# A change to a kernel

A Trainium2 kernel in raw Bass. Each change is traced through the code before it is run; then its result is given, and at the end why.

## The inputs

From the reference program:

~~~python
D_MODEL = 1024
BATCH = 1
SEQ = 512
DEPTH = 1
DEC_BATCH = 1
DEC_SEQ = 64
PAST_LEN = 512
CHUNK = 64
N_META = 16
QBLOCK = 128
EPS = 1e-6
D_SSM = 2 * D_MODEL
SSM_HEAD_DIM = 64
SSM_HEADS = D_SSM // SSM_HEAD_DIM
SSM_GROUPS = 8
SSM_HPG = SSM_HEADS // SSM_GROUPS
D_STATE = 128
CONV_W = 4
D_CONV = D_SSM + 2 * SSM_GROUPS * D_STATE
ATTN_HEADS = 16
ATTN_HEAD_DIM = 64
D_ATTN = ATTN_HEADS * ATTN_HEAD_DIM
D_FF = 2816
OFF_XBC = D_SSM
OFF_DT = OFF_XBC + D_CONV
OFF_Q = OFF_DT + SSM_HEADS
OFF_K = OFF_Q + D_ATTN
OFF_V = OFF_K + D_ATTN
OFF_F = OFF_V + D_ATTN
OFF_GS = OFF_F + ATTN_HEADS
OFF_GA = OFF_GS + D_MODEL
D_IN_PROJ = OFF_GA + D_MODEL
kernel_name = 'fox_ssd_gated_hybrid_stream'
~~~

The reference program's inputs, by name, type and shape:

~~~text
x_prompt: float32 [1, 512, 1024]
x_sample: float32 [1, 64, 1024]
cache_k: float32 [1, 1, 512, 16, 64]
cache_v: float32 [1, 1, 512, 16, 64]
cache_logf: float32 [1, 1, 512, 16]
state_ssm: float32 [1, 1, 32, 64, 128]
state_conv: float32 [1, 1, 3, 4096]
meta_tokens: float32 [16, 1024]
norm_ffn1: float32 [1, 1024]
ffn1_w_in: float32 [1, 1024, 5632]
ffn1_w_out: float32 [1, 2816, 1024]
norm_mix: float32 [1, 1024]
w_in: float32 [1, 1024, 11312]
conv_w: float32 [1, 4, 4096]
conv_b: float32 [1, 4096]
dt_bias: float32 [1, 32]
a_log: float32 [1, 32]
d_skip: float32 [1, 32]
f_bias: float32 [1, 16]
ssm_norm: float32 [1, 2048]
w_br_ssm: float32 [1, 2048, 1024]
w_br_attn: float32 [1, 1024, 1024]
w_out: float32 [1, 1024, 1024]
norm_ffn2: float32 [1, 1024]
ffn2_w_in: float32 [1, 1024, 5632]
ffn2_w_out: float32 [1, 2816, 1024]
norm_final: float32 [1024]
~~~

## The kernel

This version passes the check below. Parts that the changes do not touch are left out, as marked.

~~~python
from contextlib import ExitStack, contextmanager
import concourse.bass as bass
from concourse import mybir
F32 = mybir.dt.float32
F32R = mybir.dt.float32r
BF16 = mybir.dt.bfloat16
ALU = mybir.AluOpType
ACT = mybir.ActivationFunctionType
AX = mybir.AxisListType
P = 128
D = 1024
SAMPLE = 64
META = 16
SEQ = 512
PROMPT = META + SEQ
TOK = SAMPLE + PROMPT
PAST = 512
KT = D // P
FF = 2816
HEADS = 16
HD = 64
SSM_HEADS = 32
GROUPS = 8
NSTATE = 128
D_SSM = 2048
D_CONV = 4096
OFF_XBC = D_SSM
OFF_DT = OFF_XBC + D_CONV
OFF_Q = OFF_DT + SSM_HEADS
OFF_K = OFF_Q + D
OFF_V = OFF_K + D
OFF_F = OFF_V + D
OFF_GS = OFF_F + HEADS
OFF_GA = OFF_GS + D
EPS = 1e-6
NEG = -1e30
LEAST = 3e38
SCALE = float(HD) ** -0.5
TILES = 5
ROWS = [128, 128, 128, 128, TOK - 512]
HALF = TOK // 2
BANK = 512
PC_CONVW, PC_CONVB, PC_NORM, PC_SSMN, PC_STATE, PC_END = 0, 128, 160, 192, 208, 304
NORM_FFN1, NORM_MIX, NORM_FFN2, NORM_FINAL = range(4)
CS_ = 3
CP_ = CS_ + SAMPLE + 3
CW = CP_ + PROMPT
CO = CW - 3
CHUNKS = [(0, 64), (64, 128), (128, 256), (256, 384), (384, 512), (512, TOK)]
THIRDS = [(0, 8), (8, 8), (16, 6)]
KEPT = [(0, SAMPLE), (SAMPLE + META, TOK)]
DENSE = TOK - META
DENSE_ROWS = [128, 128, 128, 128, DENSE - 512]
class Count:
    def __init__(self, start=0):
        self.n, self.i, self.per = start, None, 0
    def __call__(self, more=0):
        v = self.n + more
        return v if self.i is None or self.per == 0 else self.i * self.per + v
    def up(self, k=1):
        self.n += k
        return self()
@contextmanager
def looped(eng, iters, counts, pers):
    base = [c.n for c in counts]
    with eng.Fori(0, iters) as i:
        for c, p in zip(counts, pers):
            c.i, c.per = i, p
        yield i
        moved = [c.n - b for c, b in zip(counts, base)]
        assert moved == list(pers), (moved, list(pers))
    for c, b, p in zip(counts, base, pers):
        c.i, c.per, c.n = None, 0, b + p * iters
class Stream:
    def __init__(self):
        self.duo = Count()
        self.uses = [Count(), Count()]
        self.out = Count(KT)
        self.act = Count(KT)
        self.dve = Count()
    def all(self):
        return [self.duo, *self.uses, self.out, self.act, self.dve]
PRIMED = 2
MID = ["z", "x", "bc", "z", "x", "bc", "v", "q0", "q1", "k"]
DUOS = len(MID)
GATE_DUOS = 8
MID += ["gate"] * GATE_DUOS
MID_SLOT = [1, 0] * (len(MID) // 2)
OUTS = {"z": TILES, "v": TILES, "x": 2, "bc": 2, "q0": 1, "q1": 1, "k": 2, "gate": 2}
MID_OUTS = sum(OUTS[k] for k in MID[:DUOS])
GATE_OUTS = 2 * GATE_DUOS
OUT_AT = [sum(OUTS[k] for k in MID[:n]) for n in range(len(MID))]
MID_PER = [10, 5, 5, MID_OUTS, MID_OUTS, 0]
JOBS = 4 * TILES
STAGES = JOBS + 2
def pieces(duos, ahead=0):
    return [("lin", n, t, ahead, ()) for n in duos for t in range(OUTS[MID[n]])]
def flat(steps):
    for step in steps:
        if step[0] == "lin":
            yield from (inner for _, inner in step[4])
        yield step
QUARTERS = {1: [(0, 0), (0, 2), (0, 3), (0, 5)], 2: [(0, 2), (0, 5), (1, 0), (1, 2)], TILES: [(0, 2), (1, 2), (2, 2), (3, 2)]}
def with_splits(steps):
    out = []
    for step in steps:
        if step[0] == "lin":
            n, t = step[1:3]
            quarters = tuple((3 * k + 2, ("split", n, c, t)) for c, (at, k) in enumerate(QUARTERS[OUTS[MID[n]]]) if at == t)
            step = step[:4] + (tuple(sorted(quarters + step[4], key=lambda inner: inner[0])), )
        out.append(step)
    return out
def conv_steps(g, j, ahead, at):
    kinds = [("tap0",), ("tap", 1), ("tap", 2), ("tap", 3), ("tanh",), ("conv",)]
    return tuple((pos, (kind[0], g, j, ahead) + kind[1:]) for pos, kind in zip(at, kinds))
SPREAD = (8, 13, 19, None, None, None)
NEXT = (None, None, None, 1, 3, 7)
def some(steps):
    return tuple(step for step in steps if step[0] is not None)
def first_pieces(ahead, within=lambda n, t: ()):
    conv = {(1, 1): some(conv_steps(0, 0, ahead, SPREAD)),
            (2, 0): some(conv_steps(0, 0, ahead, NEXT) + conv_steps(0, 1, ahead, SPREAD)),
            (2, 1): some(conv_steps(0, 1, ahead, NEXT) + conv_steps(0, 2, ahead, SPREAD))}
    order = []
    for piece in pieces([0, 1, 2], ahead):
        n, t = piece[1:3]
        inner = tuple(sorted(within(n, t) + conv.get((n, t), ()), key=lambda x: x[0]))
        order.append(piece[:4] + (inner,))
    return with_splits(order)
def ssd_window(duos, g):
    before = {6: [("rows", 1, 0)] * (g == 0)}
# ... lines 132 to 148 left out
    for at, piece in enumerate(pieces(duos)):
# ... lines 150 to 163 left out
    at = [step[1:3] for step in order].index((0, 2))
# ... lines 165 to 167 left out
    for at, piece in enumerate(pieces(range(DUOS, DUOS + GATE_DUOS))):
# ... lines 169 to 187 left out
OPENING = {(0, 0): ((14, ("rsrow",)),),
# ... lines 189 to 195 left out
FIRST_STEPS = first_pieces(0, lambda n, t: OPENING.get((n, t), ()))
SSD_STEPS = ssd_window([3, 4, 5], 0) + ssd_window([6, 7, 8, 9], 1)
LOOP_STEPS = SSD_STEPS + heads_window()
LAST_STEPS = SSD_STEPS + gates_window()
def shared(n, c):
    return MID[n] == "q1" and c % 2 == 0
def split_cols(n):
    return P if n + 1 < DUOS and MID[n + 1] in ("q0", "q1") else 256
def lin_bank(n, t, first=False):
    if first and n == 0:
        return (3, 2, 0, 1, 0)[t]
    return 3 if n == t == 0 else 2 * ((OUT_AT[n] + t) % 2)
def freed(i, n, t):
    return i * MID_OUTS + (KT + 1 + OUT_AT[n] + t + 1)
def conv_in(i, g, j):
    return freed(i, 3 * g + 1 + j // 2, j % 2)
def conv_tile(i, g, j):
    return i * 4 + (2 * g + j) if j < 2 else i * 2 + (2 * KT + (j - 2) * GROUPS + g)
def job(n):
    return n // 5, (0, 4, 3, 2, 1)[n % 5]
def score_span(t):
    before = PAST if t == 0 else t * P - SAMPLE
    return before, before + ROWS[t]
def key_blocks(t):
    return TILES if t == 0 else t + 1
def fox_ssd_hybrid_kernel(nc, x_prompt, x_sample, cache_k, cache_v, cache_logf, state_ssm, state_conv,
# ... lines 222 to 227 left out
    with ctx:
        def sb(name, shape, dt=F32, scope=ctx):
            return scope.enter_context(nc.sbuf_tensor(name, shape, dt))
        def sem(name):
            return ctx.enter_context(nc.semaphore(name))
        h_spill = nc.dram_tensor("h_spill", [P, KT * TOK], F32).ap()
        oa_spill = nc.dram_tensor("oa_spill", [KT, P, TOK], F32).ap()
        os_spill = nc.dram_tensor("os_spill", [2 * KT, P, TOK], F32).ap()
        acs_rows = nc.dram_tensor("acs_rows", [SSM_HEADS, TOK], F32).ap()
        bias0_rows = nc.dram_tensor("bias0_rows", [HEADS, 2, PAST + P], F32).ap()
        biasp_rows = nc.dram_tensor("biasp_rows", [HEADS, PROMPT], F32).ap()
# ... lines 239 to 247 left out
        mask01 = sb("mask01", [P, 2, P])
        par = sb("par", [P, PC_END])
        parh = sb("parh", [P, PC_NORM])
        dsk = sb("dsk", [P, SSM_HEADS])
        tokt = sb("tokt", [P, TILES, P])
# ... lines 253 to 255 left out
        ps = ctx.enter_context(nc.psum_tensor("ps", [P, 8 * BANK], F32))
        passed, met = sem("passed"), sem("met")
        def bank(b, n, rows=P, at=0):
            return ps[0:rows, b * BANK + at:b * BANK + at + n]
        def halves(b, rows=P, half=HALF):
            return ps[0:rows, b * BANK:(b + 2) * BANK].rearrange("p (a n) -> p a n", a=2)[:, :, 0:half]
        def spare(b, half):
            return ps[:, b * BANK:(b + 4) * BANK].rearrange("p (a n) -> p a n", a=4)[:, :, half:half + half // 2]
        def in_quarters(ap):
            return ap.rearrange("p (a n) -> p a n", a=4)
        def in_halves(ap):
            return ap.rearrange("p (a n) -> p a n", a=2)
        FFN_BUFFERS = {"h": ([P, KT], F32), "xbh": ([P, KT], F32R), "xbl": ([P, KT], F32R),
                       "act": ([P], F32), "full": ([P, 2], F32), "rs": ([P], F32), "ss": ([P], F32)}
        def ffn_buffers(scope, tag, names, tok):
            return {n: sb(n + tag, FFN_BUFFERS[n][0] + [tok], FFN_BUFFERS[n][1], scope) for n in names}
# ... lines 272 to 290 left out
        with ExitStack() as s:
# ... lines 292 to 305 left out
            cv = sb("cv", [P, 4, TOK], F32, s)
            sini = sb("sini", [P, 256], F32, s)
            sraw = sb("sraw", [P, 2, P], F32, s)
            with ExitStack() as g:
                xbt = sb("xbt", [P, 2, 384], F32, g)
                xd = sb("xd", [P, 2, 256], F32, g)
                xdd = sb("xdd", [P, 2, 256], F32, g)
                xsk = sb("xsk", [P, 2, 256], F32, g)
                eb = sb("eb", [P, 4, P], F32, g)
                mb = sb("mb", [P, 2, 4, P], F32, g)
                cbm = sb("cbm", [P, P], F32, g)
                y1 = sb("y1", [P, 256], F32, g)
                y2 = sb("y2", [P, 256], F32, g)
# ... lines 319 to 359 left out
        hi_part = sem("hi_part")
        rsb_T, rsb_ready = sem("rsb_T"), sem("rsb_ready")
        h_out, h_back = sem("h_out"), [sem("h_back%d" % n) for n in range(KT // 2)]
        dch, ach, gch = sem("dch"), sem("ach"), sem("gch")
        t_pool, t_dve, t_act, t_pe, t_in, t_out = (sem("t_" + n) for n in ("pool", "dve", "act", "pe", "in", "out"))
        heads_left, ssd_left = sem("heads_left"), sem("ssd_left")
        z_used, hist_ready = sem("z_used"), sem("hist_ready")
        tap0_ready, taps_done, tanh_ready, cv_done = sem("tap0_ready"), sem("taps_done"), sem("tanh_ready"), sem("cv_done")
        brow_in, sraw_in, sraw_T, sini_ready = sem("brow_in"), sem("sraw_in"), sem("sraw_T"), sem("sini_ready")
        dec_ready, cst_T, cst_ready, cst_out = sem("dec_ready"), sem("cst_T"), sem("cst_ready"), sem("cst_out")
        xb_T, xb_ready, cb_ready, cbm_ready = sem("xb_T"), sem("xb_ready"), sem("cb_ready"), sem("cbm_ready")
        seg_ready, e_ready, m_ready, xd_ready = sem("seg_ready"), sem("e_ready"), sem("m_ready"), sem("xd_ready")
        st_ready, s_ready, yo_ready, yd_ready = sem("st_ready"), sem("s_ready"), sem("yo_ready"), sem("yd_ready")
        y_used, yg_ready, sq_done, rv_ready = sem("y_used"), sem("yg_ready"), sem("sq_done"), sem("rv_ready")
        rt_ready, yn_ready, yT_T, yT_ready, yT_out = (sem(n) for n in ("rt_ready", "yn_ready", "yT_T", "yT_ready", "yT_out"))
        st_sample = sem("st_sample")
        sf_T, sto_ready, sto_out = sem("sf_T"), sem("sto_ready"), sem("sto_out")
        kc_in, vc_in, kc_T, kc_ready = sem("kc_in"), sem("vc_in"), sem("kc_T"), sem("kc_ready")
        ktok_T, ktok_ready, k_out, v_out = sem("ktok_T"), sem("ktok_ready"), sem("k_out"), sem("v_out")
        bias_in = [sem("bias_in0"), sem("bias_in1")]
        qk_ready, s_free, p_ready, p_T = (sem(n) for n in ("qk_ready", "s_free", "p_ready", "p_T"))
        pt_ready, pv_ready, o_ready, pz_ready = sem("pt_ready"), sem("pv_ready"), sem("o_ready"), sem("pz_ready")
        o_T, oT_ready, oT_out = sem("o_T"), sem("oT_ready"), sem("oT_out")
        stage_in = [sem("stage_in0"), sem("stage_in1")]
        fin_T, fin_ready, y_out = sem("fin_T"), sem("fin_ready"), sem("y_out")
        def rows_of(w):
            return w[0].rearrange("(k p) n -> p k n", p=P)
# ... lines 387 to 389 left out
        def state_rows(s, g):
            return s[0, 0].rearrange("(g h) p n -> g (h p) n", h=4)[bass.ds(g, 1)].rearrange(
                "g (j q) n -> q (g j) n", q=P)
        def scores(t):
            before, n = score_span(t)
            return p0[:, 0:n] if t == 0 else pp[0:ROWS[t], t % 2, SAMPLE:SAMPLE + n]
        X_MIX = KT + FF // P + 2 * KT
        SPLITS_MIX = FF // P + 3 * 4 + 2
        block = ctx.enter_context(nc.Block())
        @block.sync
        def _(sp):
            st = Stream()
            def load(slot, parts):
                sp.wait_ge(split_done, st.duo(PRIMED - 1))
                for dst, src in parts:
                    sp.dma_start(dst, src).then_inc(raw_ready[slot], 16)
                st.duo.up()
                st.uses[slot].up()
            def r(slot, k0, k1, c0, c1):
                return raw[:, slot, k0:k1, c0:c1]
            def wide(s, w, c):
                load(s, [(r(s, 0, 4, 0, 256), w[:, 0:4, bass.ds(c, 256)]),
                         (r(s, 4, KT, 0, 256), w[:, 4:KT, bass.ds(c, 256)])])
            def pair(s, w, c, apart):
                load(s, [(r(s, 0, KT, 0, P), w[:, :, bass.ds(c, P)]),
                         (r(s, 0, KT, P, 256), w[:, :, bass.ds(c + apart, P)])])
            def ffn(win, wout, slots, first=False):
                for t0, nt in THIRDS:
                    with looped(sp, nt // 2, st.all(), [2, 1, 1, 0, 0, 0]) as i:
                        for n, s in enumerate(slots):
                            if first and t0 == 0 and n == 1:
                                sp.wait_ge(x_in[1], 16 * 5)
                            pair(s, win, i * 256 + (t0 + n) * P, FF)
                    with looped(sp, 2, st.all(), [2, 1, 1, 0, 0, 0]) as i:
                        for n, s in enumerate(slots):
                            c, m = i * 512 + n * 256, nt // 2
                            load(s, [(r(s, 0, m, 0, 256), wout[:, t0:t0 + m, bass.ds(c, 256)]),
                                     (r(s, m, nt, 0, 256), wout[:, t0 + m:t0 + nt, bass.ds(c, 256)])])
            ffn(win1, wout1, (0, 1), first=True)
            load(0, [(r(0, 0, KT, 0, SSM_HEADS), winp[:, :, OFF_DT:OFF_DT + SSM_HEADS]),
                     (r(0, 0, KT, SSM_HEADS, 48), winp[:, :, OFF_F:OFF_F + HEADS])])
# ... lines 431 to 445 left out
            def load_late(n):
                if n < GATE_DUOS:
                    wide((1, 0)[n % 2], winp, (OFF_GA, OFF_GS)[n // 4] + n % 4 * 256)
                else:
                    wide((1, 0)[n % 2], wba, (n - GATE_DUOS) * 256)
            def cached(cache, c):
                return cache[0, 0].rearrange("(a p) h d -> p a (h d)", p=P)[:, :, bass.ds(c, 256)]
            def load_bias(i, hh):
                b, hd = hh % 2, i * 4 + hh
                for q in range(2):
                    sp.dma_start(bias[64 * q:64 * q + 64, b, 0:PAST + P],
                                 bias0_rows[bass.ds(hd, 1), q, :].to_broadcast([64, PAST + P])).then_inc(bias_in[b], 16)
                sp.dma_start(bias[:, b, PAST + P:], biasp_rows[bass.ds(hd, 1), :].to_broadcast([P, PROMPT]))\
                    .then_inc(bias_in[b], 16)
            def store_rows(to_sample, to_prompt, c, src, s):
                to_s = to_sample[0, 0].rearrange("t h d -> t (h d)")[:, bass.ds(c, 256)]
                to_p = to_prompt[0, 0].rearrange("t h d -> t (h d)")[:, bass.ds(c, 256)]
                sp.dma_start(to_s, src[0:64, 0, :]).then_inc(s, 16)
                sp.dma_start(to_p[0:64], src[64:128, 0, :]).then_inc(s, 16)
                sp.dma_start(to_p[64:448].rearrange("(t p) c -> p t c", p=P), src[:, 1:4, :]).then_inc(s, 16)
                sp.dma_start(to_p[448:528], src[0:80, 4, :]).then_inc(s, 16)
            def mid(now, steps):
                for step in flat(steps):
# ... lines 469 to 497 left out
                    elif kind == "cst":
                        sp.wait_ge(cst_ready, i * 2 + (PRIMED + g + 1))
                        for k, dst in enumerate((conv_sample[0, 0], conv_prompt[0, 0])):
                            for c0, n, off in ((0, 256, i * 512 + 256 * g), (256, P, i * 256 + (D_SSM + P * g)),
                                               (384, P, i * 256 + (D_SSM + D + P * g))):
                                sp.dma_start(dst[:, bass.ds(off, n)], cst[:, k, c0:c0 + n]).then_inc(cst_out, 16)
                    elif kind == "s4":
                        sp.wait_ge(yT_ready, i * 4 + (PRIMED + 2 * g + 2))
# ... lines 506 to 508 left out
                        for k, dst in enumerate((ssm_sample, ssm_prompt)):
                            sp.dma_start(state_rows(dst, i * 2 + g), sto[:, 2 * k:2 * k + 2, :]).then_inc(sto_out, 16)
                    elif kind == "fetch":
                        sp.wait_ge(yT_out, i * 32 + 32)
# ... lines 513 to 556 left out
        def _(pool):
            chain = Count()
            def link(ins):
                ins.then_inc(gch, 1)
                pool.wait_ge(gch, chain.up())
            def settle():
                pool.sem_inc(passed, 1)
            pool.sem_inc(z_used, PRIMED)
            def input_half(n):
                c = slice(n * D // 2, (n + 1) * D // 2)
                for dst, src in ((xin[0:64, 0, c], x_sample[0, :, c]), (xin[64:80, 0, c], meta_tokens[:, c]),
                                 (xin[80:128, 0, c], x_prompt[0, 0:48, c]),
                                 (xin[:, 1:4, c], x_prompt[0, 48:432, c].rearrange("(t p) c -> p t c", p=P)),
                                 (xin[0:80, 4, c], x_prompt[0, 432:512, c])):
                    pool.dma_start(dst, src).then_inc(x_in[n], 16)
            input_half(0)
            link(pool.memset(ident[:, :], 0.0))
# ... lines 574 to 593 left out
            for dst, src in ((clf[:, :, :], cache_logf[0, 0].rearrange("(a p) h -> p a h", p=P)),
                             (tcol[0:32, 0:1], dt_bias.rearrange("o h -> h o")),
                             (tcol[32:48, 0:1], f_bias.rearrange("o h -> h o")),
                             (tcol[0:32, 1:2], a_log.rearrange("o h -> h o"))):
                pool.dma_start(dst, src).then_inc(t_in, 16)
            pool.memset(tcol[0:32, 2:3], 1.0)
            link(pool.memset(tcol[32:48, 2:3], -1.0))
# ... lines 601 to 620 left out
            def mid(now, steps):
                for step in flat(steps):
# ... lines 623 to 639 left out
                        hist = par[:, PC_STATE:PC_STATE + 96].rearrange("p (r t) -> p t r", r=3)
                        pool.memset(xp[:, :, CS_ + SAMPLE:CP_], 0.0)
                        pool.tensor_copy(xp[:, 0:2, 0:3], hist[:, bass.ds(i * 4 + 2 * g, 2), :])
                        pool.tensor_copy(xp[:, 2:3, 0:3], hist[:, bass.ds(i * 2 + (16 + g), 1), :])
                        pool.tensor_copy(xp[:, 3:4, 0:3], hist[:, bass.ds(i * 2 + (24 + g), 1), :]).then_inc(hist_ready, 1)
                    elif kind == "s1":
                        t = step[2]
                        m, b, hs, tau = ROWS[t], (t + g) % 2, i * 8 + 4 * g, PRIMED + 5 * g + t
                        xv = xbt[0:m, b, 0:256].rearrange("p (h c) -> p h c", h=4)
                        pool.wait_ge(xb_ready, i * 10 + (tau + 1))
                        pool.wait_ge(yd_ready, i * 10 + (tau - 1))
                        pool.wait_ge(y_used, i * 10 + (tau - 1))
                        for dst, src in ((xd, tokt[0:m, t, bass.ds(hs + 32, 4)]), (xdd, tokt[0:m, t, bass.ds(hs + 64, 4)]),
                                         (xsk, dsk[0:m, bass.ds(hs, 4)])):
                            last = pool.tensor_tensor(dst[0:m, b, :].rearrange("p (h c) -> p h c", h=4), xv,
                                                      src.unsqueeze(2).to_broadcast([m, 4, HD]), ALU.mult)
                        last.then_inc(xd_ready, 1)
                    elif kind == "fetch":
                        pool.wait_ge(ssd_left, i + 1)
                        settle()
                        pool.memset(pp[:, :, 0:SAMPLE], 0.0).then_inc(pz_ready, 1)
                    elif kind == "stage":
                        pool.wait_ge(heads_left, 4 + g)
                        settle()
                        k0, k1 = ((0, 3), (3, KT))[g]
                        to = 0
                        for c0, c1 in KEPT:
                            pool.dma_start(G2["h"][:, k0:k1, to:to + c1 - c0], oa_spill[k0:k1, :, c0:c1].rearrange("j p t -> p j t"))\
                                .then_inc(stage_in[g], 16)
# ... lines 669 to 677 left out
            n = X_MIX + KT
            for src, t0 in ((os_spill, 0), (os_spill, KT)):
                with looped(pool, 4, [], []) as i:
                    for b in range(2):
# ... lines 682 to 684 left out
                        for c0, c1 in KEPT:
                            pool.dma_start(G2["full"][:, b, to:to + c1 - c0],
                                           src[bass.ds(i * 2 + (t0 + b), 1), :, c0:c1].rearrange("o p t -> p (o t)"))\
                                .then_inc(stage_in[b], 16)
                            to += c1 - c0
# ... lines 690 to 697 left out
        def _(act):
# ... lines 699 to 703 left out
            def link(ins):
                ins.then_inc(ach, 1)
                act.wait_ge(ach, chain.up())
            def split(slot, free_at, cols=256):
                act.wait_ge(raw_ready[slot], split_uses(slot))
                act.wait_ge(lin_out, free_at)
                act.activation(wh[:, slot, :, 0:cols], raw[:, slot, :, 0:cols], ACT.Copy).then_inc(hi_ready, 1)
            def split_quarter(slot, c, free_at, cols):
                if c == 0:
                    act.wait_ge(raw_ready[slot], split_uses(slot))
                    act.wait_ge(lin_out, free_at)
                k = slice(2 * c, 2 * c + 2)
                act.activation(wh[:, slot, k, 0:cols], raw[:, slot, k, 0:cols], ACT.Copy).then_inc(hi_ready if c == 3 else hi_part, 1)
            def split_uses(slot):
                st.uses[slot].up()
                u = st.uses[slot]
                return u.n * 32 if u.i is None or u.per == 0 else u.i * (32 * u.per) + u.n * 32
            def square(m):
                if m >= 3:
                    act.wait_ge(sq_used, roots.n * (KT - 1) + m - 2)
                dst = G["ss"][:, :] if m == 0 else G["full"][:, m % 2, :]
                act.activation(dst, G["h"][:, m, :], ACT.Square).then_inc(sq_ready, 1)
            def root(b):
                act.wait_ge(ss_summed, roots.up())
                act.activation(in_quarters(G["rs"][:, :]), spare(b, half), ACT.Sqrt, scale=1.0 / D, bias=epsb[:, 0:1])\
                    .then_inc(root_ready, 1)
            def upper_g(dst, m, which, src):
                act.activation(dst[:, m, 0:2 * half], src, ACT.Copy, scale=par[:, PC_NORM + KT * which + m:PC_NORM + KT * which + m + 1])\
                    .then_inc(xhi_ready, 1)
            def ffn(slots, hh, b, last=False):
                def gate_duo(i, n):
                    st.out.up(2)
                    act.wait_ge(a_ready, full(PRIMED + 1))
                    act.activation(G["act"][:, :], G["act"][:, :], ACT.Silu).then_inc(gated, 1)
                    act.wait_ge(full_ready, full(PRIMED + 1))
                    act.activation(hh[:, bass.ds(i * 2 + n, 1), 0:2 * half], G["full"][:, n:n + 1, :], ACT.Copy).then_inc(xhi_ready, 1)
                    full.up()
# ... lines 741 to 782 left out
            G = F1
            for dst, src in (
# ... lines 785 to 791 left out
                    (prow[0:96, 2, :], state_conv[0, 0].rearrange("r (t c) -> (r t) c", c=P))):
                act.dma_start(dst, src).then_inc(par_in, 16)
            act.dma_start(dsk[:, :], d_skip[0:1, :].to_broadcast([P, SSM_HEADS])).then_inc(dsk_in, 16)
            act.wait_ge(consts, 1)
            act.wait_ge(raw_ready[0], 32)
# ... lines 797 to 837 left out
            def mid(now, steps):
                for step in flat(steps):
# ... lines 840 to 844 left out
                    elif kind == "lin":
# ... lines 846 to 869 left out
                        elif k in ("q0", "q1"):
                            p = int(k == "q1")
                            act.activation(in_halves(qz[0:HD, 2 * p, :]), halves(b)[0:HD], ACT.Copy, scale=-SCALE)
                            act.activation(in_halves(qz[HD:P, 2 * p + 1, :]), halves(b)[HD:P], ACT.Copy, scale=-SCALE).then_inc(act_free, 1)
                        elif k == "gate":
                            out = gates[:, 2 * (n - DUOS) + t, :]
# ... lines 876 to 990 left out
            stage = [Count(1), Count(1)]
            def x_upper(dst, k, b):
                u = stage[b]
                u.up()
                act.wait_ge(stage_in[b], u.n * 32 if u.i is None else u.i * (32 * u.per) + u.n * 32)
                act.activation(dst[:, bass.ds(k, 1), 0:2 * half], G["full"][:, b:b + 1, :], ACT.Copy).then_inc(xhi_ready, 1)
            for part, dst in enumerate((xah, G["xbh"], xah)):
                act.wait_ge(lin_out, st.out())
                loads = part < 2
                with looped(act, 2, st.all() + stage, [2, 1, 1, 4, 0, 4] + [2 * loads, 2 * loads]) as i:
                    for n, s in enumerate((1, 0)):
                        split(1 - s, st.out())
                        st.duo.up()
                        for u in range(2):
# ... lines 1005 to 1009 left out
                            else:
                                act.wait_ge(dve_free, PRIMED + st.dve())
                                act.activation(dst[:, bass.ds(m, 1), 0:2 * half], G["h"][:, bass.ds(m, 1), :], ACT.Copy).then_inc(xhi_ready, 1)
            for n, s in enumerate((1, 0, 1, 0)):
                split(1 - s, st.out())
# ... lines 1015 to 1036 left out
        def _(dve):
# ... lines 1038 to 1042 left out
            def link(ins):
                ins.then_inc(dch, 1)
                dve.wait_ge(dch, chain.up())
            def split(slot, cols=256):
                dve.wait_ge(hi_ready, nsplit.up())
                dve.tensor_tensor(wl[:, slot, :, 0:cols], raw[:, slot, :, 0:cols], wh[:, slot, :, 0:cols].bitcast(F32), ALU.subtract)\
                    .then_inc(split_done, 1)
            def x_lower(dst, k, src, hi):
                dve.wait_ge(xhi_ready, xhi.up())
                dve.tensor_tensor(dst[:, bass.ds(k, 1), 0:2 * half], src, hi[:, bass.ds(k, 1), 0:2 * half].bitcast(F32), ALU.subtract)\
                    .then_inc(x_ready, 1)
            def lower_g(dst, hi, m, which):
                dve.wait_ge(xhi_ready, xhi.up())
                dve.scalar_tensor_tensor(out=dst[:, m, 0:2 * half], in0=G["h"][:, m, :],
                                         scalar=par[:, PC_NORM + KT * which + m:PC_NORM + KT * which + m + 1],
                                         in1=hi[:, m, 0:2 * half].bitcast(F32), op0=ALU.mult, op1=ALU.subtract).then_inc(x_ready, 1)
            def gather(m):
                dve.wait_ge(sq_ready, squares.up())
                if m == 0:
                    return
                if m > 1:
                    dve.wait_ge(sq_used, roots.n * (KT - 1) + m - 1)
                ins = dve.tensor_tensor(G["ss"][:, :], G["ss"][:, :], G["full"][:, m % 2, :], ALU.add)
                ins.then_inc(sq_used, 1)
                if m == KT - 1:
                    dve.wait_ge(sq_used, roots.n * (KT - 1) + m)
                    dve.sem_inc(ss_ready, 1)
            def inverse():
                dve.wait_ge(root_ready, roots.up())
                dve.reciprocal(G["rs"][:, :], G["rs"][:, :]).then_inc(rs_ready, 1)
                dve.wait_ge(rs_ready, roots())
            def add_to_h(m, b, again):
                dve.wait_ge(lin_out, st.out.up())
                if again:
                    dve.wait_ge(dve_free, st.dve(PRIMED + 1 - KT))
                hm = in_halves(G["h"][:, bass.ds(m, 1), :].rearrange("p o t -> p (o t)"))
                dve.scalar_tensor_tensor(out=hm, in0=halves(b, half=half), scalar=0.5, in1=hm, op0=ALU.mult, op1=ALU.add)\
                    .then_inc(dve_free, 1)
                st.dve.up()
            def ffn(slots, hh, hl, last=False):
                def gate_duo(i, n):
                    rs = in_halves(G["rs"][:, :])
                    dve.wait_ge(lin_out, st.out.up())
                    dve.tensor_tensor(in_halves(G["act"][:, :]), halves(4 * n, half=half), rs, ALU.mult).then_inc(a_ready, 1)
                    dve.wait_ge(lin_out, st.out.up())
                    link(dve.tensor_tensor(in_halves(G["full"][:, n, :]), halves(4 * n + 2, half=half), rs, ALU.mult))
                    dve.wait_ge(gated, hid.up())
                    dve.tensor_tensor(G["full"][:, n, :], G["full"][:, n, :], G["act"][:, :], ALU.mult).then_inc(full_ready, 1)
                    full.up()
                    dve.wait_ge(full_ready, full(PRIMED))
                    x_lower(hl, i * 2 + n, G["full"][:, n:n + 1, :], hh)
                def next_split(s):
                    split(s)
                    st.duo.up()
                    st.uses[s].up()
# ... lines 1098 to 1134 left out
            G = F1
# ... lines 1136 to 1149 left out
            def heads4(ap, m):
                return ap.unsqueeze(2).to_broadcast([m, 4, HD])
            def by_head(ap):
                return ap.rearrange("p (h c) -> p h c", h=4)
            def stage(i, n):
# ... lines 1155 to 1162 left out
                if n < JOBS:
# ... lines 1164 to 1173 left out
                    dve.tensor_tensor_reduce(out=scores(t), in0=bank(4, w, m, at=BANK - before), in1=bs, scale=1.0, scalar=LEAST,
                                             op0=ALU.add, op1=ALU.min, accum_out=mx[0:m, n % 4:n % 4 + 1]).then_inc(s_free, 1)
            def mid(now, steps):
                for step in flat(steps):
# ... lines 1178 to 1251 left out
                    elif kind == "conv":
# ... lines 1253 to 1256 left out
                        for c0, c1, to in ((0, SAMPLE, 0), (CP_ - CS_, CO, SAMPLE)):
                            ins = dve.scalar_tensor_tensor(out=cv[:, j, to:to + c1 - c0], in0=th[:, c0:c1], scalar=1.0,
                                                           in1=cvt[:, j % 2, c0:c1], op0=ALU.add, op1=ALU.mult)
                        ins.then_inc(cv_done, 1)
                    elif kind == "s1":
# ... lines 1262 to 1264 left out
                            dve.wait_ge(brow_in, i * 32 + 16 * (g + 1))
                        if tau == 0:
                            dve.wait_ge(heads_left, i + 1)
                        dve.wait_ge(m_ready, i * 10 + (PRIMED + tau))
                        for r in range(4):
                            ins = dve.tensor_scalar(eb[0:m, r, 0:m], brow[0:m, r, c:c + m],
                                                    tokt[0:m, t, bass.ds(i * 8 + (4 * g + r), 1)], 0.0, ALU.subtract, ALU.min)
                        ins.then_inc(seg_ready, 1)
                    elif kind == "s1b":
                        t = step[2]
                        m, tau = ROWS[t], 5 * g + t
                        dve.wait_ge(cb_ready, i * 10 + (tau + 1))
                        dve.tensor_tensor(cbm[0:m, 0:m], bank(5, m, m), mask01[0:m, min(t, 1), 0:m], ALU.mult).then_inc(cbm_ready, 1)
                        dve.wait_ge(cbm_ready, i * 10 + (PRIMED + tau + 1))
                        dve.wait_ge(e_ready, i * 10 + (tau + 1))
                        dve.wait_ge(yd_ready, i * 10 + (PRIMED + tau - 1))
                        dve.tensor_tensor(mb[0:m, tau % 2, :, 0:m], eb[0:m, :, 0:m],
                                          cbm[0:m, 0:m].unsqueeze(1).to_broadcast([m, 4, m]), ALU.mult).then_inc(m_ready, 1)
                    elif kind == "s2":
                        t = step[2]
                        m, tau = ROWS[t], 5 * g + t
                        dve.wait_ge(st_ready, i * 10 + (PRIMED + tau + 1))
                        if t == 0:
                            dve.wait_ge(dec_ready, i * 2 + (PRIMED + g + 1))
                            dve.wait_ge(sini_ready, i * 2 + (g + 1))
                            dve.wait_ge(sf_T, i * 2 + (g + PRIMED))
                            for r in range(4):
                                h = slice(HD * r, HD * r + HD)
                                dve.scalar_tensor_tensor(out=sfin[:, h], in0=sini[:, h], scalar=dec[:, r, 0:1],
                                                         in1=bank(7, HD, at=HD * r), op0=ALU.mult, op1=ALU.add)
                            dve.tensor_copy(spr[:, 0, :], bank(7, 256, at=256)).then_inc(s_ready, 1)
                        else:
                            dve.wait_ge(s_ready, i * 10 + (PRIMED + tau))
                            for r in range(4):
                                h = slice(HD * r, HD * r + HD)
                                ins = dve.scalar_tensor_tensor(out=spr[:, t % 2, h], in0=spr[:, (t - 1) % 2, h],
                                                               scalar=dec[:, r, t:t + 1], in1=bank(7, HD, at=HD * r),
                                                               op0=ALU.mult, op1=ALU.add)
                            ins.then_inc(s_ready, 1)
                        dve.wait_ge(yd_ready, i * 10 + (PRIMED + tau + 1))
                        dve.wait_ge(yg_ready, i * 10 + (PRIMED + tau))
                        dve.tensor_tensor(by_head(y1[0:m, :]), by_head(bank(6, 256, m)),
                                          heads4(tokt[0:m, t, bass.ds(i * 8 + (96 + 4 * g), 4)], m), ALU.mult)
                        dve.wait_ge(xd_ready, i * 10 + (tau + 1))
                        dve.tensor_tensor(y2[0:m, :], bank(6, 256, m, at=256), xsk[0:m, tau % 2, :], ALU.add).then_inc(y_used, 1)
                        dve.wait_ge(y_used, i * 10 + (PRIMED + tau + 1))
                        link(dve.tensor_tensor(y1[0:m, :], y1[0:m, :], y2[0:m, :], ALU.add))
                        if t == 0:
                            dve.wait_ge(z_used, i * 10 + (PRIMED + 5 * g + 5))
                            dve.wait_ge(yT_T, i * 4 + (PRIMED + 2 * g))
                        dve.scalar_tensor_tensor(out=yg[0:m, t, :], in0=y1[0:m, :], scalar=0.5, in1=zs[0:m, g, t, :],
                                                 op0=ALU.mult, op1=ALU.mult).then_inc(yg_ready, 1)
                    elif kind == "s3a":
                        dve.wait_ge(sq_done, i * 10 + (PRIMED + 5 * g + 5))
                        parts = (ssq[:, 0:4], ssq[0:80, 4:5])
                        for a in parts:
# ... lines 1321 to 1341 left out
            G = G2
# ... lines 1343 to 1392 left out
        def _(pe):
# ... lines 1394 to 1398 left out
            def duo_split():
                pe.wait_ge(split_done, st.duo(PRIMED + 1))
                st.duo.up()
# ... lines 1402 to 1415 left out
            def token_tile(slot, t, b, between, xh, xl):
                m = ROWS[t]
                for k in range(KT):
                    for w, x in ((wh, xh), (wh, xl), (wl, xh)):
                        ins = pe.matmul(bank(b, 256, m), x[:, k, t * P:t * P + m], w[:, slot, k, :],
                                        start=(k == 0 and w is wh and x is xh), stop=(k == KT - 1 and w is wl))
                        if k == KT - 1 and w is wl:
                            ins.then_inc(lin_out, 1)
                        between(3 * k + (w is wl) + (x is xl or w is wl))
                st.out.up()
            def sum_squares(b):
                pe.wait_ge(ss_ready, roots.up())
                for a in range(4):
                    ins = pe.matmul(bank(b + a, half // 2, at=half), ones[:, :], G["ss"][:, a * half // 2:(a + 1) * half // 2],
                                    start=True, stop=True)
                ins.then_inc(ss_summed, 1)
            def ffn(slots, xh, xl, hh, hl, sums, opening=lambda at: None):
                def gate_duo(s, n, tiles_after=None, a_between=lambda at: None, b_between=lambda at: None):
                    duo_split()
                    pe.wait_ge(dve_free, st.dve(PRIMED - 2 * (n == 0)))
                    pe.wait_ge(a_ready, hid(PRIMED - 1))
                    hid.up()
                    unit(s, 0, xh, xl, KT, 4 * n, tiles_after=tiles_after, between=a_between)
                    pe.wait_ge(full_ready, full(PRIMED - 1))
                    unit(s, 1, xh, xl, KT, 4 * n + 2, between=b_between)
                    full.up()
# ... lines 1442 to 1464 left out
            def turn(out, in_):
                k = in_.shape[0]
                return pe.transpose(out, in_, ident[0:k, 0:k])
            G = F1
# ... lines 1469 to 1473 left out
            def feature_tile(f):
                if f % 4 == 0:
                    pe.wait_ge(x_in[f // 4], 16 * 5)
                if f >= 2:
                    pe.wait_ge(act_free, f - 1)
                for t in range(TILES):
                    ins = turn(bank(4 + 2 * (f % 2), ROWS[t], at=t * P), xin[0:ROWS[t], t, f * P:(f + 1) * P])
                ins.then_inc(lin_out, 1)
            def opening(at):
                if at % 3 == 2 and at // 3 + 2 < KT:
                    feature_tile(at // 3 + 2)
                if at == 3 * KT - 1:
                    pe.wait_ge(act_free, KT)
# ... lines 1487 to 1494 left out
            def token_sums(at):
                if at == 17:
                    pe.wait_ge(ss_ready, roots.up())
                    for t in range(TILES):
                        m = ROWS[t]
                        ins = pe.matmul(bank(7, 1, m, at=504 + t), F1["ss"][:, t * P:t * P + m], ones[:, 0:1], start=True, stop=True)
                    ins.then_inc(ss_summed, 1)
# ... lines 1502 to 1519 left out
            def score(i, n):
# ... lines 1521 to 1529 left out
                pe.matmul(bank(4, before, m, at=BANK - before), q, kcT[:, p, :] if t == 0 else kT[:, p, SAMPLE:t * P],
                          start=True, stop=True)
                pe.matmul(bank(5, m, m), q, kT[:, p, t * P:t * P + m], start=True, stop=True).then_inc(qk_ready, 1)
            def turn_probs(i, k):
                t = job(k)[1]
# ... lines 1535 to 1546 left out
            def half_stage(i, h):
                n = h // 2
                if h % 2:
                    if 0 <= n - 1 < JOBS:
                        turn_probs(i, n - 1)
                    return
                if n >= 2:
                    give(i, n - 2)
                if n < JOBS:
                    score(i, n)
            def mid(i, steps):
                for step in steps:
# ... lines 1559 to 1563 left out
                        def between(now, within=step[4]):
                            mid(i, [inner for at, inner in within if at == now])
# ... lines 1566 to 1583 left out
                    elif kind == "rsrow":
                        pe.wait_ge(rs_ready, roots())
                        for t in range(TILES):
                            m = ROWS[t]
                            ins = pe.matmul(bank(4, m, at=t * P), rcol[0:m, t:t + 1].to_broadcast([m, P]), ident[0:m, 0:m],
                                            start=True, stop=True)
                        ins.then_inc(rsb_T, 1)
                    elif kind == "clf":
# ... lines 1592 to 1616 left out
                            ins = turn(bank(7, P, 3, at=j * P), xp[:, j, CW - 3:CW])
                        ins.then_inc(cst_T, 1)
                    elif kind == "s1":
                        t = step[2]
                        m, tau, c = ROWS[t], 5 * g + t, slice(t * P, t * P + ROWS[t])
                        if t == 0:
                            pe.wait_ge(cv_done, i * 8 + (PRIMED + 4 * g + 4))
                            pe.wait_ge(cst_ready, i * 2 + (PRIMED + g + 1))
                        pe.wait_ge(xb_ready, i * 10 + (PRIMED + tau))
                        for j in range(3):
                            ins = turn(bank(4, P, m, at=j * P), cv[:, j, c])
                        ins.then_inc(xb_T, 1)
                        pe.wait_ge(cbm_ready, i * 10 + (PRIMED + tau))
                        pe.matmul(bank(5, m, m), cv[:, 2, c], cv[:, 3, c], start=True, stop=True).then_inc(cb_ready, 1)
                    elif kind == "s2":
                        t = step[2]
                        m, tau, c = ROWS[t], 5 * g + t, slice(t * P, t * P + ROWS[t])
                        b = tau % 2
                        if t:
                            pe.wait_ge(s_ready, i * 10 + (PRIMED + tau))
                        pe.wait_ge(y_used, i * 10 + (PRIMED + tau))
                        pe.matmul(bank(6, 256, m), cv[:, 3, c], spr[:, (t - 1) % 2, :] if t else sini[:, :],
                                  start=True, stop=True).then_inc(yo_ready, 1)
                        pe.wait_ge(xd_ready, i * 10 + (tau + 1))
                        pe.wait_ge(xb_ready, i * 10 + (PRIMED + tau + 1))
                        pe.wait_ge(s_ready, i * 10 + (PRIMED + tau))
                        if t == 0:
                            pe.matmul(bank(7, 256), xbt[0:64, b, 256:384], xdd[0:64, b, :], start=True, stop=True)\
                                .then_inc(st_sample, 1)
                            pe.wait_ge(st_sample, i * 2 + (g + 1))
                            pe.matmul(bank(7, 256, at=256), xbt[64:128, b, 256:384], xdd[64:128, b, :], start=True, stop=True)\
                                .then_inc(st_ready, 1)
                        else:
                            pe.matmul(bank(7, 256), xbt[0:m, b, 256:384], xdd[0:m, b, :], start=True, stop=True)\
                                .then_inc(st_ready, 1)
                        pe.wait_ge(m_ready, i * 10 + (PRIMED + tau + 1))
                        for r in range(4):
                            ins = pe.matmul(bank(6, HD, m, at=256 + HD * r), mb[0:m, b, r, 0:m], xd[0:m, b, HD * r:HD * r + HD],
                                            start=True, stop=True)
                        ins.then_inc(yd_ready, 1)
                    elif kind == "s3":
                        pe.wait_ge(yn_ready, i * 2 + (g + 1))
                        pe.wait_ge(y_used, i * 10 + (PRIMED + 5 * g + 5))
                        pe.wait_ge(s_ready, i * 10 + (PRIMED + 5 * g + 5))
                        for j, b in enumerate((6, 4)):
                            for t in range(TILES):
                                ins = turn(bank(b, ROWS[t], at=t * P), yg[0:ROWS[t], t, j * P:(j + 1) * P])
                            ins.then_inc(yT_T, 1)
# ... lines 1665 to 1670 left out
                    elif kind == "enter":
# ... lines 1672 to 1674 left out
                        for n in range(3):
                            for t in range(2 * n, min(2 * n + 2, TILES)):
                                for p in range(2):
                                    ins = turn(bank(4 + n, P, ROWS[t], at=t % 2 * 256 + p * P), kT[:, p, t * P:t * P + ROWS[t]])
# ... lines 1679 to 1727 left out
_INS = ["x_prompt", "x_sample", "cache_k", "cache_v", "cache_logf", "state_ssm", "state_conv", "meta_tokens",
        "norm_ffn1", "ffn1_w_in", "ffn1_w_out", "norm_mix", "w_in", "conv_w", "conv_b", "dt_bias", "a_log", "d_skip",
        "f_bias", "ssm_norm", "w_br_ssm", "w_br_attn", "w_out", "norm_ffn2", "ffn2_w_in", "ffn2_w_out", "norm_final"]
_OUTS = [(1, SEQ, D), (1, SAMPLE, D), (1, 1, PROMPT, HEADS, HD), (1, 1, PROMPT, HEADS, HD), (1, 1, PROMPT, HEADS),
         (1, 1, SSM_HEADS, HD, NSTATE), (1, 1, 3, D_CONV), (1, 1, SAMPLE, HEADS, HD), (1, 1, SAMPLE, HEADS, HD),
         (1, 1, SAMPLE, HEADS), (1, 1, SSM_HEADS, HD, NSTATE), (1, 1, 3, D_CONV)]
def kernel(**inputs):
# ... lines 1735 to 1740 left out
    for name in _INS:
        a = _np.ascontiguousarray(inputs[name])
        arrays[f"in_{name}_dram"] = a
        args.append(nc.dram_tensor(f"in_{name}_dram", a.shape, _mybir.dt.from_np(a.dtype), kind="ExternalInput").ap())
    for i, shape in enumerate(_OUTS):
        args.append(nc.dram_tensor(f"out_{i}_dram", shape, _mybir.dt.float32, kind="ExternalOutput").ap())
# ... lines 1747 to 1750 left out
~~~

## The check

Each version is built for the chip and then run in the instruction-level simulator with its race detector on. The run must end, and the outputs must be finite and agree with the reference within bounds. A version can fail by a data race, a semaphore race, a deadlock, NaN or inf, wrong values, a read of memory that it has not written, or a refusal by the build. The simulator fills memory that was never written with NaN and refuses most reads of bytes that still belong to an earlier tile. The race detector takes semaphore waits and drains, with what follows from them, as order. Queue order serves between TensorE's matmuls and transposes, except in the row-tile case below; on another engine it does not order a compute instruction's write after an earlier compute instruction's read, whatever the distance. It also counts as data races, when nothing orders them, two engines on one PSUM bank and 32-partition quadrant, reads included; two matmuls from different row tiles of one tiling mode into one bank and quadrant; and two Pool instructions in which different Q7 cores both read or both write the same 16 partitions, the cores being counted from each operand's start partition. A wait on an engine's compute instruction covers its earlier compute instructions. Most reads of SBUF or PSUM bytes last written under another tensor's name are refused, padding included.

## Change 1, to the kernel above

~~~diff
--- before.py
+++ after.py
@@ -369,6 +369,7 @@
         dec_ready, cst_T, cst_ready, cst_out = sem("dec_ready"), sem("cst_T"), sem("cst_ready"), sem("cst_out")
         xb_T, xb_ready, cb_ready, cbm_ready = sem("xb_T"), sem("xb_ready"), sem("cb_ready"), sem("cbm_ready")
         seg_ready, e_ready, m_ready, xd_ready = sem("seg_ready"), sem("e_ready"), sem("m_ready"), sem("xd_ready")
+        xdd_ready, xsk_ready = sem("xdd_ready"), sem("xsk_ready")
         st_ready, s_ready, yo_ready, yd_ready = sem("st_ready"), sem("s_ready"), sem("yo_ready"), sem("yd_ready")
         y_used, yg_ready, sq_done, rv_ready = sem("y_used"), sem("yg_ready"), sem("sq_done"), sem("rv_ready")
         rt_ready, yn_ready, yT_T, yT_ready, yT_out = (sem(n) for n in ("rt_ready", "yn_ready", "yT_T", "yT_ready", "yT_out"))
@@ -649,11 +650,11 @@
                         pool.wait_ge(xb_ready, i * 10 + (tau + 1))
                         pool.wait_ge(yd_ready, i * 10 + (tau - 1))
                         pool.wait_ge(y_used, i * 10 + (tau - 1))
-                        for dst, src in ((xd, tokt[0:m, t, bass.ds(hs + 32, 4)]), (xdd, tokt[0:m, t, bass.ds(hs + 64, 4)]),
-                                         (xsk, dsk[0:m, bass.ds(hs, 4)])):
-                            last = pool.tensor_tensor(dst[0:m, b, :].rearrange("p (h c) -> p h c", h=4), xv,
-                                                      src.unsqueeze(2).to_broadcast([m, 4, HD]), ALU.mult)
-                        last.then_inc(xd_ready, 1)
+                        for dst, src, done in ((xdd, tokt[0:m, t, bass.ds(hs + 64, 4)], xdd_ready),
+                                               (xd, tokt[0:m, t, bass.ds(hs + 32, 4)], xd_ready),
+                                               (xsk, dsk[0:m, bass.ds(hs, 4)], xsk_ready)):
+                            pool.tensor_tensor(dst[0:m, b, :].rearrange("p (h c) -> p h c", h=4), xv,
+                                               src.unsqueeze(2).to_broadcast([m, 4, HD]), ALU.mult).then_inc(done, 1)
                     elif kind == "fetch":
                         pool.wait_ge(ssd_left, i + 1)
                         settle()
@@ -1274,7 +1275,7 @@
                         t = step[2]
                         m, tau = ROWS[t], 5 * g + t
                         dve.wait_ge(cb_ready, i * 10 + (tau + 1))
-                        dve.tensor_tensor(cbm[0:m, 0:m], bank(5, m, m), mask01[0:m, min(t, 1), 0:m], ALU.mult).then_inc(cbm_ready, 1)
+                        dve.tensor_tensor(cbm[0:m, 0:m], bank(5, m, m, at=P * (tau % 2)), mask01[0:m, min(t, 1), 0:m], ALU.mult).then_inc(cbm_ready, 1)
                         dve.wait_ge(cbm_ready, i * 10 + (PRIMED + tau + 1))
                         dve.wait_ge(e_ready, i * 10 + (tau + 1))
                         dve.wait_ge(yd_ready, i * 10 + (PRIMED + tau - 1))
@@ -1305,7 +1306,7 @@
                         dve.wait_ge(yg_ready, i * 10 + (PRIMED + tau))
                         dve.tensor_tensor(by_head(y1[0:m, :]), by_head(bank(6, 256, m)),
                                           heads4(tokt[0:m, t, bass.ds(i * 8 + (96 + 4 * g), 4)], m), ALU.mult)
-                        dve.wait_ge(xd_ready, i * 10 + (tau + 1))
+                        dve.wait_ge(xsk_ready, i * 10 + (tau + 1))
                         dve.tensor_tensor(y2[0:m, :], bank(6, 256, m, at=256), xsk[0:m, tau % 2, :], ALU.add).then_inc(y_used, 1)
                         dve.wait_ge(y_used, i * 10 + (PRIMED + tau + 1))
                         link(dve.tensor_tensor(y1[0:m, :], y1[0:m, :], y2[0:m, :], ALU.add))
@@ -1626,8 +1627,8 @@
                         for j in range(3):
                             ins = turn(bank(4, P, m, at=j * P), cv[:, j, c])
                         ins.then_inc(xb_T, 1)
-                        pe.wait_ge(cbm_ready, i * 10 + (PRIMED + tau))
-                        pe.matmul(bank(5, m, m), cv[:, 2, c], cv[:, 3, c], start=True, stop=True).then_inc(cb_ready, 1)
+                        pe.wait_ge(cbm_ready, i * 10 + (PRIMED + tau - 1))
+                        pe.matmul(bank(5, m, m, at=P * (tau % 2)), cv[:, 2, c], cv[:, 3, c], start=True, stop=True).then_inc(cb_ready, 1)
                     elif kind == "s2":
                         t = step[2]
                         m, tau, c = ROWS[t], 5 * g + t, slice(t * P, t * P + ROWS[t])
@@ -1637,7 +1638,7 @@
                         pe.wait_ge(y_used, i * 10 + (PRIMED + tau))
                         pe.matmul(bank(6, 256, m), cv[:, 3, c], spr[:, (t - 1) % 2, :] if t else sini[:, :],
                                   start=True, stop=True).then_inc(yo_ready, 1)
-                        pe.wait_ge(xd_ready, i * 10 + (tau + 1))
+                        pe.wait_ge(xdd_ready, i * 10 + (tau + 1))
                         pe.wait_ge(xb_ready, i * 10 + (PRIMED + tau + 1))
                         pe.wait_ge(s_ready, i * 10 + (PRIMED + tau))
                         if t == 0:
@@ -1649,6 +1650,7 @@
                         else:
                             pe.matmul(bank(7, 256), xbt[0:m, b, 256:384], xdd[0:m, b, :], start=True, stop=True)\
                                 .then_inc(st_ready, 1)
+                        pe.wait_ge(xd_ready, i * 10 + (tau + 1))
                         pe.wait_ge(m_ready, i * 10 + (PRIMED + tau + 1))
                         for r in range(4):
                             ins = pe.matmul(bank(6, HD, m, at=256 + HD * r), mb[0:m, b, r, 0:m], xd[0:m, b, HD * r:HD * r + HD],
~~~

### Trace

**Step 1. The hunks.**
- H1: declares semaphores `xdd_ready`, `xsk_ready`.
- H2 (Pool "s1"): the three products are reordered to `xdd`, `xd`, `xsk`; each increments its own semaphore instead of one `xd_ready` on the last.
- H3 (VectorE "s1b"): the read of PSUM bank 5 moves to column `P * (tau % 2)`; writes `cbm`, increments `cbm_ready`.
- H4 (VectorE "s2"): the wait before reading `xsk` becomes `xsk_ready`.
- H5 (TensorE "s1"): the bank 5 matmul writes at column `P * (tau % 2)`; its wait on `cbm_ready` drops by one.
- H6 (TensorE "s2"): the wait before the bank 7 matmuls becomes `xdd_ready`.
- H7 (TensorE "s2"): a wait on `xd_ready` is added before the matmuls that read `xd`.

**Step 2. H1 and the counts.** Two more semaphores against the 256 on the core, of which some are reserved. The printed declarations come to roughly ninety; those in the omitted lines cannot be counted, and the growth is two. Are the new ones primed? The old waits on `xd_ready` are `i * 10 + (tau + 1)` with no `PRIMED` term, so `xd_ready` starts at 0. The new waits use the same form. Each semaphore gets one increment per Pool "s1": value 1 after i=0, tau=0; value 6 after g=1, t=0; 10 per outer trip. The wait `i * 10 + tau + 1` names exactly the increment of the same tile, from one engine. Counts agree.

**Step 3. H2, the readers of each product.**
- `xdd[.., b, :]` is read by the bank 7 matmuls, behind `pe.wait_ge(xdd_ready, ...)` (H6).
- `xd[.., b, ..]` is read by the four `bank(6, HD, m, at=256 + HD * r)` matmuls, behind H7.
- `xsk[0:m, tau % 2, :]` is read by VectorE, behind H4.

Pool's slot is `b = (t + g) % 2`; the readers use `(5 * g + t) % 2`, the same parity. Overwrites of slot b two tiles later are still behind `pool.wait_ge(yd_ready, i * 10 + (tau - 1))` and the same wait on `y_used`, with Pool's `tau = PRIMED + 5 * g + t`: for local tile 2 the value is 3, the increment of tile 0. Each read-after-write and write-after-read has its line.

**Step 4. H2, Q7 cores.** All operands start at partition 0 with `m` rows, so core k handles partitions 16k..16k+15 in each of the three instructions. The reordering makes no two different cores share partitions.

**Step 5. Does weakening the TensorE wait free `xbt` too early?** All three Pool products read `xv = xbt[0:m, b, 0:256]`. Formerly TensorE's wait on `xd_ready` covered all three. Now TensorE's waits cover `xdd` and `xd` only; `yd_ready` of tile tau no longer implies the `xsk` product has finished reading `xbt`. The writer of `xbt` and its waits are in omitted lines. One printed chain helps: TensorE "s2" of tau+1 waits `y_used >= PRIMED + tau + 1`, which follows `dve.wait_ge(xsk_ready, ...)` of tau. Whether the refill of slot b for tau+2 sits behind that chain depends on `ssd_window` and the ScalarE lines, which are left out; this stays open and carries no weight in the verdict.

**Step 6. H3 and H5, addresses.** `bank(5, m, m, at=...)` covers columns `5 * 512 + at` to `+ m`. tau even: columns 0..127 of bank 5; tau odd: 128..255; for t=4, m=80: 0..79 at tau=4, 128..207 at tau=9. Both slots lie inside the 512 columns of bank 5, partitions 0..m-1. Writer and reader use the same `tau = 5 * g + t`, so `dve.wait_ge(cb_ready, i * 10 + (tau + 1))` still delivers freshly written bytes. Each matmul has `start=True, stop=True`; a start clears bits and not data, so the other slot's values survive.

**Step 7. H5, the semaphore arithmetic.** `cbm_ready` is primed: VectorE waits for its own increment with `i * 10 + (PRIMED + tau + 1)`, so the read of tile tau raises it to 3 + tau at i=0.
- Old wait `PRIMED + tau`: tau=1 needs 3, the read of tile 0.
- New wait `PRIMED + tau - 1`: tau=0 needs 1, tau=1 needs 2, both met by the priming; tau=2 needs 3, the read of tile 0; tau=5 needs 6, the read of tile 3; tau=9 needs 10, the read of tile 7.

So the matmul of tile tau is ordered after the read of tau-2, the same slot, and by this line no longer after the read of tau-1.

**Step 8. Is a different slot enough?** The read of tau-1 and the write of tau touch disjoint columns, but the same bank 5 and the same quadrants (partitions 0..127, or 0..79). The Trainium skill, "PSUM — Partial Sum Buffer", states that two engines on one bank and quadrant collide even at disjoint columns, and that guarding is by bank and quadrant rather than by address. The check counts this pair as a data race. An order between VectorE's read for tau-1 and TensorE's write for tau is therefore still required.

**Step 9. Does another printed wait supply it?** TensorE "s1" of tau=1 has, before the matmul, `pe.wait_ge(xb_ready, i * 10 + (PRIMED + tau))`: the copy out of bank 4 for tile 0, which follows `xb_T` and, on the printed lines, involves no VectorE "s1b". The waits on `cv_done` and `cst_ready` apply at t=0 only. The remaining candidate is TensorE "s2" of tile 0, whose `pe.wait_ge(m_ready, i * 10 + (PRIMED + tau + 1))` follows VectorE's bank 5 read of tile 0. It would cover the write only if "s2" of tau-1 is issued before "s1" of tau. That order is set in `ssd_window`, which is left out. The printed code points the other way: `xbt`, `xd`, `xdd`, `xsk` and `mb` each hold two slots, and Pool "s1" and VectorE "s1b" of tau wait only for `yd_ready` of tau-2, which allows "s1" to run one tile ahead of "s2". With "s1"(1) ahead of "s2"(0), TensorE has seen nothing from VectorE later than the read of tile -1, that is, only the priming. No printed line then orders `dve.tensor_tensor(cbm..., bank(5, m, m, at=0)...)` against `pe.matmul(bank(5, m, m, at=128)...)`.

**Step 10. Other users of bank 5.** `score` writes `bank(5, m, m)`, "enter" writes banks 4 to 6, and "s3" spills from bank 4 into bank 5 at `at = 4 * P`. "s3" waits for `y_used` at `PRIMED + 5 * g + 5`, after VectorE's last tile of the group, which covers the reads. The first "s1" of a group waits on `cv_done`, a VectorE increment whose place relative to the previous group's last "s1b" is in omitted lines.

**Step 11. Deadlock.** H5 only lowers a wait. H4, H6 and H7 wait on increments no later than the old single one. No new cycle forms.

**Step 12. Weighing.** The semaphore split closes on its printed lines, apart from the open `xbt` question, which would also be a data race. The bank 5 change removes the one explicit order between VectorE's read of tile tau-1 and TensorE's write of tile tau and replaces it with a column offset that the bank rule does not accept. The first exposure is i=0, g=0, tau=1. The residual chance of a pass rests on the unseen step order. The forecast is a PSUM bank conflict on bank 5, reported as a data race.

Verdict before the run: it fails with a data race (chance of passing: 14 in 100).

### Result

The version failed with a data race.

~~~text
PsumBankConflict: PSUM bank conflict (core 0): PE WRITE(ps) and the earlier DVE READ(ps) both use PSUM bank 5, partitions 0-31, and nothing orders them: the earlier instruction is DVE instruction #248 and engine PE is only synchronized with DVE instructions through #243.
Prior Instruction I-5694 : DVE TensorTensor wait:S[cb_ready]>=1 out=[dt.float32@cbm_set:[[128, 128], [1, 128]]] in=[dt.float32@ps_set+2560:[[4096, 128], [1, 128]], dt.float32@mask01_set:[[256, 128], [1, 128]]] op=AluOpType.mult  update:S[cbm_ready]++1
Current Instruction I-11161 :  PE Matmult wait:S[cbm_ready]>=2 out=[dt.float32@ps_set+2688:[[4096, 128], [1, 128]]] in=[dt.float32@cv_set+1904:[[2368, 128], [1, 128]], dt.float32@cv_set+1312:[[2368, 128], [1, 128]]] start_tensor_calc=True stop_tensor_calc=True tile_size=(128, 128) tile_position=(0, 0)  update:S[cb_ready]++1
~~~

## Trying a fix

Steps 8 and 9 found it: DVE #248 reads offset 2560, PE writes 2688 after `cbm_ready>=2`, knowing DVE only through #243. The repair restores H5's bank-wide wait. Step 5's open `xbt` question is closed too: `xd` goes last, so `xd_ready` again covers all three products.

~~~diff
--- before.py
+++ after.py
@@ -652,6 +652,6 @@
                         pool.wait_ge(y_used, i * 10 + (tau - 1))
                         for dst, src, done in ((xdd, tokt[0:m, t, bass.ds(hs + 64, 4)], xdd_ready),
-                                               (xd, tokt[0:m, t, bass.ds(hs + 32, 4)], xd_ready),
-                                               (xsk, dsk[0:m, bass.ds(hs, 4)], xsk_ready)):
+                                               (xsk, dsk[0:m, bass.ds(hs, 4)], xsk_ready),
+                                               (xd, tokt[0:m, t, bass.ds(hs + 32, 4)], xd_ready)):
                             pool.tensor_tensor(dst[0:m, b, :].rearrange("p (h c) -> p h c", h=4), xv,
                                                src.unsqueeze(2).to_broadcast([m, 4, HD]), ALU.mult).then_inc(done, 1)
@@ -1628,5 +1628,5 @@
                             ins = turn(bank(4, P, m, at=j * P), cv[:, j, c])
                         ins.then_inc(xb_T, 1)
-                        pe.wait_ge(cbm_ready, i * 10 + (PRIMED + tau - 1))
+                        pe.wait_ge(cbm_ready, i * 10 + (PRIMED + tau))
                         pe.matmul(bank(5, m, m, at=P * (tau % 2)), cv[:, 2, c], cv[:, 3, c], start=True, stop=True).then_inc(cb_ready, 1)
                     elif kind == "s2":
~~~

At tau=1 the wait becomes 3, the increment of DVE's tile 0 read, as in the passing kernel, so no deadlock is added. `yd_ready` again follows every Pool read of `xbt`, while `xdd` keeps its early signal. Counts stay one per tile. The remaining risk is a left-out line that waits on `xd_ready` or takes `st_ready` as the end of all three products; the refill most likely follows TensorE's later `xb_T`, which makes a pass likely. Chance of passing: 87 in 100.

The patched version passed the check.

The run confirms the two edits together; the patched version was not run on a chip. The restored wait cures the fault. It gives up the one-tile overlap in bank 5, which leaves the column offset without use, and `xd` loses its earlier place before `xsk`. The split semaphores and the early `xdd_ready` stay. The reorder guesses at the left-out refill of `xbt`: the pass shows no race in the patched order, but no run tried the restored wait with the change's own order, so the need for the reorder is not shown.

## Why change 1 failed

The deciding rule is in the Trainium skill, "PSUM — Partial Sum Buffer": two engines on one bank and 32-partition quadrant collide even at disjoint columns. Before the change, the wait for `PRIMED + tau` ordered each bank 5 matmul after VectorE's read of the previous tile. A chip would be harmed when the two overlap: that page reports status 1004 and wrong data for colliding reads.

The trace in hindsight. The forecast was right, by the real cause. Steps 7 and 8 decided it.

Step 9 is false in "TensorE has seen nothing from VectorE later than the read of tile -1, that is, only the priming": at t = 0 TensorE waits on `cv_done`, a VectorE increment, and the message shows a later VectorE instruction known to it, though still one before the read.

Step 9 inferred the order in the left-out `ssd_window`; the message bears it out, since the matmul of tile 1 was issued without the order that the `m_ready` wait of "s2" of tile 0 would give. Step 7 inferred the priming from VectorE's printed wait on its own increment; the lines that prime `cbm_ready` are left out.

Step 5's `xbt` doubt stays open for the change's own order of products: the first run stopped earlier, and the patched version put `xd` last. At step 10's group boundary the restored wait orders the first matmul of a group after the last read of the group before, and the patched version passed.

To carry over. When a change double-buffers a PSUM output by column offset and loosens the wait by one tile, compute the bank and quadrant of both slots. If they share a bank and any quadrant, TensorE's write must still be ordered after the other engine's read of the previous tile, by this wait or by another chain of waits.
